# A change to a kernel

A Trainium2 kernel in Tile for eight cores. Each change is traced through the code before it is run; then its result is given, and at the end why.

## The inputs

From the reference program:

~~~python
D_MODEL = 1024
BATCH = 1
SEQ = 256
DEPTH = 1
DEC_BATCH = 1
DEC_SEQ = 2048
PAST_LEN = 128
CONV_WIDTH = D_MODEL // 2
CONV_GROUPS = 8
CONV_TAPS = 3
N_HEADS = 8
QK_NOPE_DIM = 64
QK_ROPE_DIM = 32
V_HEAD_DIM = 64
ATTN_WIDTH = N_HEADS * V_HEAD_DIM
Q_LORA_RANK = 384
KV_LORA_RANK = 256
MIX_WIDTH = CONV_WIDTH + ATTN_WIDTH
ROPE_THETA = 10000.0
Q_BLOCK = 128
NORM_EPS = 1e-6
SPLIT_SIZES = (CONV_WIDTH, CONV_WIDTH, CONV_WIDTH, CONV_WIDTH,
               Q_LORA_RANK, KV_LORA_RANK, QK_ROPE_DIM, ATTN_WIDTH)
IN_WIDTH = 4 * CONV_WIDTH + Q_LORA_RANK + KV_LORA_RANK + QK_ROPE_DIM + ATTN_WIDTH
kernel_name = "hymba_shortconv_mla_sandwich_encoder"
_drawn_inputs = setup_float32
def setup_float32(seed: int = 0) -> dict:
    key = jax.random.key(0)
    ks = jax.random.split(key, 12)
    f32 = jnp.float32
    nrm = lambda k, shp, scale: (jax.random.normal(k, shp, f32) * scale)
    return {
        "x_prompt": nrm(ks[0], (BATCH, SEQ, D_MODEL), 1.0),
        "x_sample": nrm(ks[1], (DEC_BATCH, DEC_SEQ, D_MODEL), 1.0),
        "norm_pre": 1.0 + nrm(ks[2], (DEPTH, D_MODEL), 0.02),
        "w_in": nrm(ks[3], (DEPTH, D_MODEL, IN_WIDTH), D_MODEL ** -0.5),
        "conv_w": nrm(ks[4], (DEPTH, CONV_TAPS, CONV_WIDTH), CONV_TAPS ** -0.5),
        "q_norm": 1.0 + nrm(ks[5], (DEPTH, Q_LORA_RANK), 0.02),
        "w_uq": nrm(ks[6], (DEPTH, Q_LORA_RANK, N_HEADS * (QK_NOPE_DIM + QK_ROPE_DIM)), Q_LORA_RANK ** -0.5),
        "kv_norm": 1.0 + nrm(ks[7], (DEPTH, KV_LORA_RANK), 0.02),
        "w_ukv": nrm(ks[8], (DEPTH, KV_LORA_RANK, N_HEADS * (QK_NOPE_DIM + V_HEAD_DIM)), KV_LORA_RANK ** -0.5),
        "w_out": nrm(ks[9], (DEPTH, MIX_WIDTH, D_MODEL), MIX_WIDTH ** -0.5),
        "norm_post": 1.0 + nrm(ks[10], (DEPTH, D_MODEL), 0.02),
    }
def setup_float32(seed=0):
    import zlib
    import numpy as np
    out = dict(_drawn_inputs(seed))
    spreads = {}
    factors = {'q_norm': 8.0, 'kv_norm': 8.0, 'norm_post': 4.123}
    for name, (base, spread) in spreads.items():
        noise = np.random.default_rng([zlib.crc32(name.encode()), seed]).standard_normal(out[name].shape)
        drawn = base * np.exp(spread * noise) if base else spread * noise
        out[name] = __import__('jax').numpy.asarray(drawn.astype(out[name].dtype))
    for name, factor in factors.items():
        out[name] = (out[name] * factor).astype(out[name].dtype)
    return out
def setup_inputs():
    return {k: jnp.asarray(v).astype(jnp.bfloat16) for k, v in setup_float32(0).items()}
~~~

## The kernel

This version passes the check below. Parts that the changes do not touch are left out, as marked.

~~~python
import math
import numpy as np
import concourse.bass as bass
import concourse.tile as tile
from concourse.libnrt import PhysicalAddress, get_dma_mask_from_physical, logical_to_physical_core_id
from concourse import mybir
F32 = mybir.dt.float32
F16 = mybir.dt.float16
BF = mybir.dt.bfloat16
AF = mybir.ActivationFunctionType
ALU = mybir.AluOpType
AX = mybir.AxisListType
ENG = mybir.EngineType
D = 1024
NT = 292
NK = 290
PO = 258
H = 8
EPS = 1e-6
GROUPS = [list(range(8))]
def input_shard_spec():
    return {}
def _tables():
    inv = 1.0 / (10000.0 ** (np.arange(0, 32, 2, dtype=np.float32) / 32.0))
    tab = np.ones((8, 128, 2 * NT + 1), np.float32)
    for r in range(8):
        pos = np.zeros(NT, np.float32)
        pos[1:257] = r * 256 + np.arange(256)
        pos[259:291] = r * 32 + np.arange(32)
        ang = (pos[None, :] * inv[:, None].astype(np.float32)).astype(np.float32)
        c, s = np.cos(ang), np.sin(ang)
        for j in range(4):
            tab[r, 32 * j : 32 * j + 32, 0:NT] = np.concatenate([c, c])
            tab[r, 32 * j : 32 * j + 32, NT : 2 * NT] = np.concatenate([-s, s])
        if r == 0:
            tab[r, 35, 2 * NT] = 0.0
            tab[r, 1, 2 * NT] = 0.0
        if r == 7:
            tab[r, 0, 2 * NT] = 0.0
            tab[r, 34, 2 * NT] = 0.0
    return tab
def kernel(tc: tile.TileContext, ins: dict, outs: list) -> None:
    nc = tc.nc
    tab_d = nc.inline_tensor(_tables(), name="rope_tab")
    fold_np = np.stack([np.tile(np.eye(32), (4, 4)), np.tile(np.eye(64), (2, 2))], axis=1).astype(np.float32)
    fold_d = nc.inline_tensor(fold_np, name="fold")
    with (
        tc.sbuf_pool(name="cst", bufs=1) as cst,
        tc.sbuf_pool(name="wk", bufs=2) as wk,
        tc.psum_pool(name="ps", bufs=1) as ps,
        tc.manual_schedule(engines={ENG.PE, ENG.Activation, ENG.DVE, ENG.Pool, ENG.SP}),
    ):
        _body(tc, nc, ins, outs, tab_d, fold_d, cst, wk, ps)
def _body(tc, nc, ins, outs, tab_d, fold_d, cst, wk, ps):
    xs, xp = ins["x_sample"], ins["x_prompt"]
    w_in, w_uq, w_ukv, w_out = ins["w_in"], ins["w_uq"], ins["w_ukv"], ins["w_out"]
    y_p, y_s = outs
    state = {}
    def S(dt=F32, shape=None):
        return ps.tile(shape or [128, 512], dt, name="pS", tag="S", bufs=4)
    def Tt(dt=F32, shape=None):
        return ps.tile(shape or [128, 512], dt, name="pT", tag="T", bufs=3)
    def O():
        return ps.tile([128, 512], F32, name="pO", tag="O")
    x_sb = [cst.tile([128, D], BF, name=f"x{i}", tag=f"x{i}") for i in range(3)]
    xpo = cst.tile([128, 256], BF, name="xpo")
    gpo = cst.tile([128, 256], BF, name="gpo")
    fold = cst.tile([128, 2, 128], F32, name="fold")
    gpq = cst.tile([128, 512], BF, name="gpq")
    rows = cst.tile([25, 128], BF, name="rows")
    tab = cst.tile([128, 2 * NT + 1], F32, name="tab")
    ident = cst.tile([128, 128], F16, name="ident")
    ident_b = cst.tile([128, 128], BF, name="ident_b")
    warm = cst.tile([128, 512], BF, name="warm", tag="cv")
    ones256 = cst.tile([128, 128], BF, name="ones256")
    ones128 = cst.tile([128, 128], BF, name="ones128")
    lnc = cst.tile([128, 1], F32, name="lnc")
    def wtile(n, name):
        return cst.tile([128, 8, n], BF, name=name, tag=name)
    wkv, wql = wtile(288, "wkv"), wtile(384, "wql")
    wza, wzc, wu, wc, wb = (wtile(512, nm) for nm in ("wza", "wzc", "wu", "wc", "wb"))
    wukv = cst.tile([128, 2, 1024], BF, name="wukv", tag="wukv")
    wuq = cst.tile([128, 3, 768], BF, name="wuq", tag="wuq")
    wo = cst.tile([128, 8, D], BF, name="wo")
    gpost = cst.tile([128, D], BF, name="gpost")
    def wload(eng, t, c0, c1):
        eng.dma_start(t[:], w_in[0, :, c0:c1].rearrange("(k p) c -> p k c", p=128))
    KT = cst.tile([97, H, NK], F16, name="KT")
    nc.vector.memset(warm[:], 0.0)
    nc.vector.memset(KT[96:97, :, :], 1.0)
    nc.scalar.preload_act_table_set("natural_log_exp_and_others")
    nc.gpsimd.dma_start(rows[0:8, :], ins["norm_pre"][0].rearrange("(k p) -> k p", p=128))
    nc.gpsimd.dma_start(rows[8:11, :], ins["q_norm"][0].rearrange("(k p) -> k p", p=128))
    nc.gpsimd.dma_start(rows[11:13, :], ins["kv_norm"][0].rearrange("(k p) -> k p", p=128))
    nc.gpsimd.dma_start(rows[13:25, :], ins["conv_w"][0].rearrange("t (k p) -> (t k) p", p=128))
    pid = nc.partition_id([ENG.SP])
    pid_a = nc.partition_id([ENG.Activation])
    nc.sync.dma_start(x_sb[0][:], xs[0, bass.ds(pid * 256, 128), :])
    nc.scalar.dma_start(x_sb[1][:], xs[0, bass.ds(pid_a * 256 + 128, 128), :])
    nc.sync.dma_start(x_sb[2][2:34, :], xp[0, bass.ds(pid * 32, 32), :])
    nc.scalar.dma_start(x_sb[2][0:1, :], xs[0, bass.ds((pid_a * 256 + 256) % 2048, 1), :])
    nc.sync.dma_start(x_sb[2][1:2, :], xp[0, bass.ds((pid * 32 + 255) % 256, 1), :])
    nc.scalar.dma_start(x_sb[2][35:36, :], xs[0, bass.ds((pid_a * 256 + 2047) % 2048, 1), :])
    nc.sync.dma_start(x_sb[2][34:35, :], xp[0, bass.ds((pid * 32 + 32) % 256, 1), :])
    wload(nc.sync, wkv, 2432, 2720)
    nc.sync.dma_start(tab[:], tab_d[bass.ds(pid, 1), :, :].rearrange("o p t -> (o p) t"))
    nc.sync.dma_start(wukv[:], w_ukv[0].rearrange("(k p) c -> p k c", p=128))
    wload(nc.sync, wql, 2048, 2432)
    nc.sync.dma_start(wuq[:], w_uq[0].rearrange("(k p) c -> p k c", p=128))
    wload(nc.sync, wza, 2720, 3232)
    wload(nc.sync, wzc, 1536, 2048)
    nc.gpsimd.memset(ident[:], 0.0)
    nc.gpsimd.affine_select(
        out=ident[:], in_=ident[:], compare_op=ALU.not_equal, fill=1.0, base=0, pattern=[[-1, 128]], channel_multiplier=1
    )
    nc.vector.tensor_copy(ident_b[:], ident[:])
    nc.vector.memset(ones256[:], 1.0 / 256)
    nc.vector.memset(ones128[:], 1.0 / 128)
    nc.vector.memset(lnc[:], 0.5 * math.log(3.0) - 0.5 * math.log(96.0))
    V = cst.tile([128, 2, H, 65], BF, name="V")
    Vp = cst.tile([32, H, 65], BF, name="Vp")
    latkv = cst.tile([128, 2, 388], F16, name="latkv")
    sqkv = cst.tile([128, 2, NT], BF, name="sqkv")
    wkp = cst.tile([128, 8, 128], BF, name="wkp", tag="wkp")
    wk_c = cst.tile([128, 2, 512], BF, name="wk_c")
    wqn = cst.tile([128, 3, 512], BF, name="wqn", tag="wqn")
    wqp = cst.tile([128, 3, 2, 256], BF, name="wqp", tag="wqp")
    nc.vector.memset(latkv[:, :, NT:388], 0.0)
    nc.gpsimd.memset(wkp[:, :, 64:128], 0.0)
    nc.gpsimd.memset(V[:, :, :, 64:65], 1.0)
    nc.gpsimd.memset(Vp[:, :, 64:65], 1.0)
    pw = O()
    def spin(n):
        for _ in range(n):
            nc.tensor.matmul(pw[:], warm[:, 0:128], warm[:], start=True, stop=True)
    hT = cst.tile([128, 8, NT], F16, name="hT", tag="hT")
    scal = cst.tile([128, 25], F32, name="scal")
    sq_junk = cst.tile([128, D], BF, name="sq_junk")
    sq_junk2 = cst.tile([128, D], BF, name="sq_junk2", tag="gz")
    ssb = cst.tile([128, 1], F32, name="ssb")
    ssc = cst.tile([128, 1], F32, name="ssc")
    ss3 = [cst.tile([128, 1], F32, name=f"ssx{i}") for i in range(3)]
    ln3 = [cst.tile([128, 1], F32, name=f"lnx{i}") for i in range(3)]
    rs3 = [cst.tile([128, 1], F32, name=f"rsx{i}") for i in range(3)]
    dg3 = [cst.tile([128, 128], F16, name=f"dg{i}", tag=f"y{i}0") for i in range(3)]
    sizes = (128, 128, 36)
    def x_rstd(i):
        n = sizes[i]
        nc.scalar.activation(ln3[i][:n, :], ss3[i][:n, :], AF.Ln, scale=1.0 / D, bias=EPS)
        nc.scalar.activation(rs3[i][:n, :], ln3[i][:n, :], AF.Exp, scale=-0.5)
    def x_sq(i):
        n = sizes[i]
        nc.scalar.activation(sq_junk[:n, :], x_sb[i][:n, :], AF.Square, accum_out=ss3[i][:n, :])
    def x_diag(i):
        n = sizes[i]
        src = identm if i == 2 else ident
        nc.gpsimd.tensor_scalar_mul(dg3[i][:n, :n], src[:n, :n], rs3[i][:n, 0:1])
    def x_t(i):
        n = sizes[i]
        pts = [S()[:].rearrange("p (b t) -> p b t", t=128) for _ in range(2)]
        for k in range(8):
            nc.tensor.matmul(
                pts[k // 4][:, k % 4, 0:n], x_sb[i][:n, k * 128 : (k + 1) * 128], dg3[i][:n, :n],
                start=True, stop=True,
            )
        return pts
    def g_mul(dst, src, k0, k1):
        gb = scal[:, k0:k1].unsqueeze(2)
        nc.vector.tensor_tensor(dst, src, gb.to_broadcast(list(dst.shape)), ALU.mult)
    identm = cst.tile([128, 36], F16, name="identm")
    spin(10)
    pr = Tt(BF, [128, 32])
    nc.tensor.transpose(pr[:, 0:25], rows[:, :], ident_b[0:25, 0:25])
    nc.scalar.activation(sq_junk[:, 0:512], x_sb[0][:, 0:512], AF.Square, accum_out=ss3[0][:])
    nc.vector.scalar_tensor_tensor(
        sq_junk2[:, 0:512], x_sb[0][:, 512:1024], 1.0, x_sb[0][:, 512:1024], ALU.mult, ALU.mult, accum_out=ssb[:]
    )
    nc.vector.tensor_scalar(ssb[:], ssb[:], 1.0 / D, EPS, ALU.mult, ALU.add)
    nc.scalar.activation(ln3[0][:], ss3[0][:], AF.Ln, scale=1.0 / D, bias=ssb[:, 0:1])
    nc.scalar.activation(rs3[0][:], ln3[0][:], AF.Exp, scale=-0.5)
    x_diag(0)
    nc.vector.scalar_tensor_tensor(
        sq_junk2[:, 0:768], x_sb[1][:, 0:768], 1.0, x_sb[1][:, 0:768], ALU.mult, ALU.mult, accum_out=ss3[1][:]
    )
    nc.scalar.activation(sq_junk[:, 768:1024], x_sb[1][:, 768:1024], AF.Square, accum_out=ssc[:])
    nc.vector.tensor_scalar(ss3[1][:], ss3[1][:], 1.0 / D, EPS, ALU.mult, ALU.add)
    nc.scalar.activation(ln3[1][:], ssc[:], AF.Ln, scale=1.0 / D, bias=ss3[1][:, 0:1])
    nc.scalar.activation(rs3[1][:], ln3[1][:], AF.Exp, scale=-0.5)
    nc.vector.tensor_copy(scal[:], pr[:, 0:25])
    x_diag(1)
    pt = x_t(0)
    spin(2)
    g_mul(hT[:, 0:4, 1:129], pt[0], 0, 4)
    g_mul(hT[:, 4:6, 1:129], pt[1][:, 0:2, :], 4, 6)
    for k in (6, 7):
        nc.scalar.activation(hT[:, k, 1:129], pt[1][:, k - 4, :], AF.Copy, scale=scal[:, k : k + 1])
    x_sq(2)
    x_rstd(2)
    pt = x_t(1)
    spin(3)
    g_mul(hT[:, 0:4, 129:257], pt[0], 0, 4)
    g_mul(hT[:, 4:8, 129:257], pt[1], 4, 8)
    nc.gpsimd.tensor_copy(wkp[:, :, 0:32], wkv[:, :, 256:288])
    nc.gpsimd.tensor_copy(wkp[:, :, 32:48], wkv[:, :, 272:288])
    nc.gpsimd.tensor_copy(wkp[:, :, 48:64], wkv[:, :, 256:272])
    nc.gpsimd.tensor_scalar_mul(identm[0:36, :], ident[0:36, 0:36], tab[0:36, 2 * NT : 2 * NT + 1])
    x_diag(2)
    for k in range(2):
        nc.gpsimd.tensor_copy(
            wk_c[:, k, :].rearrange("p (h d) -> p h d", d=64),
            wukv[:, k, :].rearrange("p (h e) -> p h e", e=128)[:, :, 0:64],
        )
    for k in range(3):
        src = wuq[:, k, :].rearrange("p (h e) -> p h e", e=96)
        pe = wqp[:, k, 0, :].rearrange("p (h e) -> p h e", e=32)
        sw = wqp[:, k, 1, :].rearrange("p (h e) -> p h e", e=32)
        nc.gpsimd.tensor_copy(pe, src[:, :, 64:96])
        nc.gpsimd.tensor_copy(sw[:, :, 0:16], src[:, :, 80:96])
        nc.gpsimd.tensor_copy(sw[:, :, 16:32], src[:, :, 64:80])
    def proj(out, w, c):
        for k in range(8):
            nc.tensor.matmul(out, w[:, k, c * 128 : (c + 1) * 128], hT[:, k, :], start=(k == 0), stop=(k == 7))
    rk = cst.tile([128, NT], F32, name="rk")
    mq = cst.tile([128, NT], F32, name="mq")
    latq = cst.tile([128, 3, NT], F16, name="latq")
    sqq = cst.tile([128, 3, NT], BF, name="sqq")
    kr = cst.tile([32, 2, NT], F32, name="kr")
    kpe = cst.tile([32, NT], F16, name="kpe")
    pkv = [S(), S()]
    def proj_kv(c, t0, t1):
        for k in range(8):
            nc.tensor.matmul(
                pkv[c][:, t0:t1], wkv[:, k, c * 128 : (c + 1) * 128], hT[:, k, t0:t1], start=(k == 0), stop=(k == 7)
            )
    proj_kv(0, 1, 257)
    pt = x_t(2)
    for e in range(2):
        k0, k1 = 4 * e, 4 * e + 4
        g_mul(hT[:, k0:k1, 257:292], pt[e][:, :, 0:35], k0, k1)
        g_mul(hT[:, k0:k1, 0:1], pt[e][:, :, 35:36], k0, k1)
    proj_kv(1, 1, 257)
    proj_kv(0, 257, NT)
    proj_kv(1, 257, NT)
    for k in range(2):
        nc.scalar.activation(sqkv[:, k, 1:NT], pkv[k][:, 1:NT], AF.Square)
    pkp = S()
    proj(pkp[:, 0:NT], wkp, 0)
    nc.vector.tensor_tensor(kr[:, 0, :], pkp[0:32, 0:NT], tab[0:32, 0:NT], ALU.mult)
    nc.vector.tensor_tensor(kr[:, 1, :], pkp[32:64, 0:NT], tab[32:64, NT : 2 * NT], ALU.mult)
    pss = O()
    for k in range(2):
        nc.tensor.matmul(pss[:, 1:NT], ones256[:], sqkv[:, k, 1:NT], start=(k == 0), stop=(k == 1))
    nc.scalar.activation(rk[:, 1:NT], pss[:, 1:NT], AF.Ln, bias=EPS)
    nc.scalar.activation(rk[:, 1:NT], rk[:, 1:NT], AF.Exp, scale=-0.5)
    pqs = [Tt()[:, 0:NT], Tt()[:, 0:NT]]
    for k in range(2):
        proj(pqs[k], wql, k)
        nc.scalar.activation(sqq[:, k, :], pqs[k], AF.Square)
    for k in range(2):
        nc.vector.scalar_tensor_tensor(
            latkv[:, k, 1:NT], pkv[k][:, 1:NT], scal[:, 11 + k : 12 + k], rk[:, 1:NT], ALU.mult, ALU.mult
        )
    nc.vector.tensor_tensor(kpe[:], kr[:, 0, :], kr[:, 1, :], ALU.add)
    nc.vector.tensor_copy(KT[64:96, :, :], kpe[:, 1 : 1 + NK].unsqueeze(1).to_broadcast([32, H, NK]))
    def k_up(jj):
        pk = [S(), S()]
        for j2 in range(2):
            j = 2 * jj + j2
            for k in range(2):
                nc.tensor.matmul(
                    pk[j2][:, 1:NT], wk_c[:, k, j * 128 : (j + 1) * 128], latkv[:, k, 1:NT],
                    start=(k == 0), stop=(k == 1),
                )
        for j2 in range(2):
            for e in range(2):
                dst, src = KT[0:64, 4 * jj + 2 * j2 + e, :], pk[j2][64 * e : 64 * e + 64, 1 : 1 + NK]
                if jj:
                    nc.scalar.activation(dst, src, AF.Copy)
                else:
                    nc.vector.tensor_copy(dst, src)
    def v_up(j, p):
        o = (1, 129, 259)[j]
        for k in range(2):
            nc.tensor.matmul(
                p[:, :], latkv[:, k, o : o + 128],
                wukv[:, k, :].rearrange("p (h e) -> p h e", e=128)[:, :, 64:128],
                start=(k == 0), stop=(k == 1),
            )
    k_up(0)
    k_up(1)
    KTa = cst.tile([97, 8, H, NK], F16, name="KTa")
    Va = cst.tile([128, 8, 2, H, 65], BF, name="Va")
    Vpa = cst.tile([128, 2, H, 65], BF, name="Vpa")
# ... lines 294 to 298 left out
    )
    wload(nc.gpsimd, wu, 0, 512)
    for k in range(3):
        src = wuq[:, k, :].rearrange("p (h e) -> p h e", e=96)
        nc.gpsimd.tensor_copy(wqn[:, k, :].rearrange("p (h d) -> p h d", d=64), src[:, :, 0:64])
    pqs.append(Tt()[:, 0:NT])
    proj(pqs[2], wql, 2)
    nc.scalar.activation(sqq[:, 2, :], pqs[2], AF.Square)
    pza = [S(), S()]
    proj(pza[0][:, 0:NT], wza, 0)
    pssq = O()
    for k in range(3):
        nc.tensor.matmul(pssq[:, 0:NT], ones128[:], sqq[:, k, :], start=(k == 0), stop=(k == 2))
    nc.scalar.activation(mq[:], pssq[:, 0:NT], AF.Ln, bias=3 * EPS)
    nc.scalar.activation(mq[:], mq[:], AF.Exp, scale=-0.5, bias=lnc[:, 0:1])
    for k in range(3):
        nc.vector.scalar_tensor_tensor(
            latq[:, k, :], pqs[k], scal[:, 8 + k : 9 + k], mq[:], ALU.mult, ALU.mult
        )
    proj(pza[1][:, 0:NT], wza, 1)
    gz = cst.tile([128, 4, NT], BF, name="gz", tag="gz")
    gc = cst.tile([128, 4, NT], BF, name="gc")
    for e in range(2):
        nc.scalar.activation(gz[:, e, :], pza[e][:, 0:NT], AF.Silu)
    QT = cst.tile([97, H, NK], F16, name="QT")
    rab = cst.tile([128, 2, 2, NT], F16, name="rab", tag="rab")
    ra, rb = rab[:, 0], rab[:, 1]
    mixT = cst.tile([128, 8, NK], BF, name="mixT")
    tap = cst.tile([128, 3, NK], F32, name="tap", tag="wqp")
    cu = cst.tile([128, 4, NT], BF, name="cu", tag="wkp")
    cv = cst.tile([128, 4, NK], BF, name="cv", tag="cv")
    u_sb = cst.tile([128, 4, NT], BF, name="u_sb")
    def q_pe(e, dst, t0):
        for j in range(2):
            p = S()
            for k in range(3):
                nc.tensor.matmul(
                    p[:, 0:NT], wqp[:, k, e, j * 128 : j * 128 + 128], latq[:, k, :], start=(k == 0), stop=(k == 2)
                )
            nc.vector.tensor_tensor(dst[:, j, :], p[:, 0:NT], tab[:, t0 : t0 + NT], ALU.mult)
    def q_nope(jj):
        pp = [Tt(), Tt()] if jj else [S(), S()]
        for j2 in range(2):
            j = 2 * jj + j2
            for k in range(3):
                nc.tensor.matmul(
                    pp[j2][:, 0:NT], wqn[:, k, j * 128 : j * 128 + 128], latq[:, k, :], start=(k == 0), stop=(k == 2)
                )
        for j2 in range(2):
            for e in range(2):
                dst, src = QT[0:64, 4 * jj + 2 * j2 + e, :], pp[j2][64 * e : 64 * e + 64, 1 : 1 + NK]
                if jj:
                    nc.scalar.activation(dst, src, AF.Copy)
                else:
                    nc.vector.tensor_copy(dst, src)
    def gate(w, dst, j, alloc):
        p = alloc()
        proj(p[:, 0:NT], w, j)
        nc.scalar.activation(dst[:, j, :], p[:, 0:NT], AF.Silu)
    def conv_u(j):
        p = Tt()
        proj(p[:, 0:NT], wu, j)
        nc.scalar.activation(u_sb[:, j, :], p[:, 0:NT], AF.Copy)
    def proj_mm2(out, w, c):
        for k in range(8):
            mm2(out, w[:, k, c * 128 : (c + 1) * 128], hT[:, k, :], start=(k == 0), stop=(k == 7))
    def conv_c(j):
        p = S()
        proj(p[:, 0:NT], wc, j)
        wt = [scal[:, 13 + 4 * t + j : 14 + 4 * t + j] for t in range(3)]
        nc.vector.tensor_tensor(cu[:, j, :], p[:, 0:NT], u_sb[:, j, :], ALU.mult)
        for t in range(3):
            nc.gpsimd.tensor_scalar_mul(tap[:, t, :], cu[:, j, t : t + NK], wt[t])
        nc.gpsimd.tensor_add(tap[:, 0, :], tap[:, 0, :], tap[:, 1, :])
        nc.gpsimd.tensor_add(tap[:, 0, :], tap[:, 0, :], tap[:, 2, :])
        nc.gpsimd.tensor_mul(cv[:, j, :], tap[:, 0, :], gc[:, j, 1 : 1 + NK])
    def conv_b(j):
        p = S()
        (proj if j < 2 else proj_mm2)(p[:, 0:NT], wb, j)
        nc.vector.tensor_tensor(mixT[:, j, :], p[:, 1 : 1 + NK], cv[:, j, :], ALU.mult)
    gate(wza, gz, 2, S)
    gate(wza, gz, 3, S)
    q_pe(0, ra, 0)
    q_pe(1, rb, NT)
    for h in range(H):
        sl = slice(32 * (h % 4), 32 * (h % 4) + 32)
        (nc.vector if h < 4 else nc.gpsimd).tensor_tensor(
            QT[64:96, h, :], ra[sl, h // 4, 1 : 1 + NK], rb[sl, h // 4, 1 : 1 + NK], ALU.add
        )
    pv0, pv1, pv2 = Tt(), Tt(), S()
    v_up(0, pv0)
    v_up(1, pv1)
    v_up(2, pv2)
    nc.scalar.activation(V[:, 0, :, 0:64], pv0[:, :].rearrange("p (h d) -> p h d", d=64), AF.Copy)
    nc.scalar.activation(V[:, 1, :, 0:64], pv1[:, :].rearrange("p (h d) -> p h d", d=64), AF.Copy)
    nc.vector.tensor_copy(Vp[:, :, 0:64], pv2[0:32, :].rearrange("p (h d) -> p h d", d=64))
    m = cc.remote_dma_broadcast_einops(
# ... lines 396 to 398 left out
    m += cc.remote_dma_broadcast_einops(
        Vpa[:].rearrange("p a h d -> p a (h d)"), Vp[:].rearrange("p h d -> p (h d)"),
        remote_sem=cc.sems[1], repeat="R (a p) f -> S (R p) a f", sizes={"a": 2},
    )
    wload(nc.gpsimd, wc, 1024, 1536)
    wload(nc.gpsimd, wb, 512, 1024)
    nc.gpsimd.dma_start(wo[:], w_out[0].rearrange("(k p) c -> p k c", p=128))
    nc.gpsimd.dma_start(gpost[:], ins["norm_post"][0].partition_broadcast(128))
    nc.gpsimd.memset(fold[0:1, 0, 0:1], 0.0)
    nc.sync.dma_start(fold[:], fold_d[:, :, :])
    for j in range(4):
        js = slice(256 * j, 256 * j + 256)
        nc.sync.dma_start(xpo[32 * j : 32 * j + 32, :], xp[0, bass.ds(pid * 32, 32), js])
        nc.sync.dma_start(gpo[32 * j : 32 * j + 32, :], ins["norm_post"][0][js].partition_broadcast(32))
    xq2 = cst.tile([128, 2, 512], BF, name="xq2", tag="x1")
    xq = [xq2[:, 0], xq2[:, 1]]
    for e in range(2):
        es, eq = slice(512 * e, 512 * e + 512), slice(64 * e, 64 * e + 64)
        for j in range(2):
            nc.sync.dma_start(xq[j][eq, :], xs[0, bass.ds(pid * 256 + 128 + 64 * j, 64), es])
        nc.sync.dma_start(gpq[eq, :], ins["norm_post"][0][es].partition_broadcast(64))
    cc.wait_inc(cc.sems[0], n, acquire=[KTa[:]])
    cc.wait_inc(cc.sems[1], m, acquire=[Va[:], Vpa[:]])
    gather.__exit__(None, None, None)
    q_nope(0)
    q_nope(1)
    gate(wzc, gc, 0, Tt)
    gate(wzc, gc, 1, Tt)
    n = 16
    units = [[(h, 0, 128, 0)] for h in range(H)]
# ... lines 429 to 431 left out
    att_all = cst.tile([128, 3, 512], BF, name="att_all", tag="wukv")
    att = [att_all[:, 0, 0:256], att_all[:, 0, 256:512], att_all[:, 1, 0:256], att_all[:, 1, 256:512]]
    att_p = att_all[0:32, 2]
    PTa = cst.tile([128, 2, 16, 128], BF, name="PTa", tag="wza")
    PTb = cst.tile([128, 16, 128], BF, name="PTb", tag="wql")
    PTs = [PTa[:, 0], PTa[:, 1], PTb[:]]
    PT = {}
    def mm2(out, lhsT, rhs, start=True, stop=True):
        for c in (0, 64):
            nc.tensor.matmul(
                out[c : c + 64, :], lhsT[:, c : c + 64], rhs, start=start, stop=stop,
                tile_position=(0, c), skip_group_check=True,
            )
    def s_pass(i, c):
        if c == 0:
            state[i] = wk.tile([128, 4], F32, name="nm2", bufs=6)
        nm2 = state[i]
        p = S()
        for h, q, nq, o in units[i]:
            nc.tensor.matmul(
                p[o : o + nq, :], QT[0:96, h, q : q + nq], KTa[0:96, 2 * c : 2 * c + 2, h, 0:256],
                start=True, stop=True, tile_position=(0, o), skip_group_check=True,
            )
        nc.vector.tensor_reduce(nm2[:, c : c + 1], p[:], AX.X, ALU.max, negate=True)
        if c == 3:
            nm = wk.tile([128, 1], F16, name="nm", bufs=6)
            nc.vector.tensor_reduce(nm[:], nm2[:], AX.X, ALU.min)
            state[i] = nm
    def row(i):
        h, q, nq, _ = units[i][0]
        nh = len(units[i])
        pm = Tt()[:, 0:128]
        if i < 8:
            nc.tensor.matmul(pm, state[i][:, 0:1].to_broadcast([128, 128]), ident[:], start=True, stop=True)
        else:
            nc.tensor.matmul(
                pm[64:128, :], state[i][:, 0:1].to_broadcast([128, 64]), ident[:], start=True, stop=True,
                tile_position=(0, 64), skip_group_check=True,
            )
        dst, src = QT[96:97, h : h + 2 * nh - 1 : 2, q : q + nq], pm[96:97, :].rearrange("p (h q) -> p h q", q=nq)
        if i < 13:
            nc.scalar.activation(dst, src, AF.Copy)
        else:
            nc.vector.tensor_copy(dst, src)
    def st_pass(i, c):
        pt = PTs[i % 3]
        PT[i] = pt
        p = Tt()
        for e in range(4):
            kt = 4 * c + e
            r, hf = kt // 2, kt % 2
            for h, q, nq, o in units[i]:
                (nc.tensor.matmul if i < 8 else mm2)(
                    p[:, e * 128 + o : e * 128 + o + nq], KTa[0:97, r, h, hf * 128 : hf * 128 + 128],
                    QT[0:97, h, q : q + nq], start=True, stop=True,
                )
        nc.scalar.activation(
            pt[:, 4 * c : 4 * c + 4, :], p[:].rearrange("p (k q) -> p k q", q=128), AF.Exp
        )
    def norm(g, ob, s0, s1):
        rc = wk.tile([128, 4], F32, name="rc")
        nc.vector.reciprocal(rc[:, s0:s1], ob[:, :, 64])
        nc.vector.tensor_tensor(
            att[g].rearrange("p (h d) -> p h d", d=64)[:, s0:s1, :],
            ob[:, :, 0:64], rc[:, s0:s1].unsqueeze(2).to_broadcast([128, s1 - s0, 64]), ALU.mult,
        )
    def pv(i, half):
# ... lines 499 to 501 left out
        if half == 0 and i == n - 1:
            state["o"] = S()[:, 0:65].rearrange("p (h d) -> p h d", d=65)
        ob, pt, slot = state["o"], PT[i], 0 if i == n - 1 else hh
        for kt in range(8 * half, 8 * half + 8):
            for h, q, nq, o in units[i]:
                nc.tensor.matmul(
                    ob[o : o + nq, slot, :], pt[:, kt, o : o + nq], Va[:, kt // 2, kt % 2, h, :],
                    start=(kt == 0), stop=(kt == 15), tile_position=(0, o), skip_group_check=True,
                )
        if half == 1:
# ... lines 512 to 517 left out
    def att_t(g, blocks=(0, 1)):
        pm = S(BF, [128, 2, 128])
        for e in blocks:
            if g == 0:
                nc.tensor.transpose(pm[:, e, :], att[g][:, e * 128 : (e + 1) * 128], ident_b[:])
            else:
                for c in (0, 64):
                    nc.tensor.transpose(
                        pm[c : c + 64, e, :], att[g][:, e * 128 + c : e * 128 + c + 64], ident_b[:],
                        tile_position=(0, c),
                    )
        e0, e1 = blocks[0], blocks[-1] + 1
        if g < 2:
            ms, qs, gs, src = slice(4 + 2 * g, 6 + 2 * g), slice(0, 128), slice(1, 129), pm[:]
        else:
            ms, q = slice(4 + 2 * e0, 4 + 2 * e1), 128 + 64 * (g - 2)
            qs, gs = slice(q, q + 64), slice(q + 1, q + 65)
            src = pm[:, e0:e1, :].rearrange("p e (x q) -> p (e x) q", q=64)
        nc.vector.tensor_tensor(
            mixT[:, ms, qs], src, gz[:, ms.start - 4 : ms.stop - 4, gs], ALU.mult
        )
    KTp = cst.tile([97, 2, H, 128], F16, name="KTp", tag="wuq")
# ... lines 540 to 545 left out
    def p_s():
        p = S()[:]
        for h in range(H):
            nc.tensor.matmul(
                p[(h % 4) * 32 : (h % 4) * 32 + 32, (h // 4) * 256 : (h // 4) * 256 + 256],
                QT[0:96, h, PO : PO + 32], KTa[0:96, :, h, PO : PO + 32],
                start=True, stop=True, tile_position=(0, (h % 4) * 32), skip_group_check=True,
            )
        nm = cst.tile([128, 2], F16, name="nmp")
        nc.vector.tensor_reduce(nm[:], p.rearrange("p (g k) -> p g k", g=2), AX.X, ALU.max, negate=True)
        pst["nm"] = nm
    def p_row():
        pm = Tt()
        for g in range(2):
            nc.tensor.matmul(
                pm[:, g * 128 : g * 128 + 128], pst["nm"][:, g : g + 1].to_broadcast([128, 128]), ident[:],
                start=True, stop=True,
            )
        nc.scalar.activation(
            QT[96:97, :, PO : PO + 32], pm[96:97, 0:256].rearrange("p (h q) -> p h q", q=32), AF.Copy
        )
    def p_st():
        p = Tt()
        for a in range(2):
            for h in range(H):
                i = a * 8 + h
                nc.tensor.matmul(
                    p[:, i * 32 : i * 32 + 32], KTp[0:97, a, h, :],
                    QT[0:97, h, PO : PO + 32], start=True, stop=True,
                )
        ptp = cst.tile([128, 16, 32], BF, name="ptp")
        nc.scalar.activation(ptp[:], p[:].rearrange("p (k q) -> p k q", q=32), AF.Exp)
        pst["pt"] = ptp
    def p_pv():
# ... lines 580 to 586 left out
        rc = cst.tile([32, 2, 4], F32, name="rcp")
# ... lines 588 to 594 left out
    def p_t():
        pm = S(BF, [128, 4, 32])
        for c in range(4):
            nc.tensor.transpose(pm[:, c, :], att_p[:, c * 128 : (c + 1) * 128], ident_b[0:32, 0:32])
        nc.vector.tensor_tensor(
            mixT[:, 4:8, PO : PO + 32], pm[:], gz[:, :, PO + 1 : PO + 33], ALU.mult
        )
    Y0 = [cst.tile([128, 512], BF, name=f"Y0{e}", tag=f"y{e}0") for e in range(2)]
    Yq = [cst.tile([128, 512], BF, name=f"Yq{e}", tag=f"yq{e}") for e in range(2)]
    Y2 = cst.tile([128, 256], BF, name="Y2", tag="y20")
    Ya0 = [cst.tile([128, 8, 512], BF, name=f"Ya0{e}", tag=("wu", "wc")[e]) for e in range(2)]
    Yaq = [cst.tile([128, 8, 512], BF, name=f"Yaq{e}", tag=("wb", "wzc")[e]) for e in range(2)]
    Ya2 = cst.tile([128, 7, 256], BF, name="Ya2", tag="wkv")
    yt = [cst.tile([128, D], BF, name=f"yt{i}", tag=("wqn", "wqp", "rab")[i]) for i in range(3)]
    p0, ss0 = [], []
    def out_mm(e):
        p = S()
        for k in range(8):
            mm2(p, mixT[:, k, 0:128], wo[:, k, e * 512 : e * 512 + 512], start=(k == 0), stop=(k == 7))
        p0.append(p)
    def out_sq(e):
        ss0.append(wk.tile([128, 1], F32, name=f"sso{e}"))
        nc.scalar.activation(sq_junk[:, e * 512 : e * 512 + 512], p0[e][:], AF.Square, accum_out=ss0[e][:])
    def out_norm():
        bias = wk.tile([128, 1], F32, name="bias")
        lnv = wk.tile([128, 1], F32, name="lnv")
        rstd = wk.tile([128, 1], F32, name="rstd")
        nc.vector.tensor_scalar(bias[:], ss0[0][:], 1.0 / D, EPS, ALU.mult, ALU.add)
        nc.scalar.activation(lnv[:], ss0[1][:], AF.Ln, scale=1.0 / D, bias=bias[:, 0:1])
        nc.scalar.activation(rstd[:], lnv[:], AF.Exp, scale=-0.5)
        for e in range(2):
            t, es = yt[0][:, e * 512 : e * 512 + 512], slice(e * 512, e * 512 + 512)
            nc.vector.scalar_tensor_tensor(t, p0[e][:], rstd[:, 0:1], gpost[:, es], ALU.mult, ALU.mult)
            nc.vector.tensor_tensor(Y0[e][:], t, x_sb[0][:, es], ALU.add)
    pq = {}
    def q_mm(j, ks):
        if j not in pq:
            pq[j] = [S()[:, 0:256] for _ in range(2)]
        for c in range(2):
            for k in ks:
                for e in range(2):
                    nc.tensor.matmul(
                        pq[j][c][64 * e : 64 * e + 64, :], mixT[:, k, 128 + 64 * j : 192 + 64 * j],
                        wo[:, k, e * 512 + c * 256 : e * 512 + c * 256 + 256],
                        start=(k == 0), stop=(k == 7), tile_position=(0, 64 * e), skip_group_check=True,
                    )
    def q_sq(j):
        ss = wk.tile([128, 2], F32, name="ssq")
        for c in range(2):
            nc.scalar.activation(
                sq_junk[:, 256 * c : 256 * c + 256], pq[j][c], AF.Square, accum_out=ss[:, c : c + 1]
            )
        pst["ssq"] = ss
    def q_norm(j):
        pf = Tt()
        for c in range(2):
            mm2(pf[:, 0:1], fold[:, 1, :], pst["ssq"][:, c : c + 1], start=(c == 0), stop=(c == 1))
        lnv = wk.tile([128, 1], F32, name="lnv")
        rstd = wk.tile([128, 1], F32, name="rstd")
        nc.scalar.activation(lnv[:], pf[:, 0:1], AF.Ln, scale=1.0 / D, bias=EPS)
        nc.scalar.activation(rstd[:], lnv[:], AF.Exp, scale=-0.5)
        for c in range(2):
            t, cs = yt[1][:, 512 * j + 256 * c : 512 * j + 256 * c + 256], slice(256 * c, 256 * c + 256)
            nc.vector.scalar_tensor_tensor(t, pq[j][c], rstd[:, 0:1], gpq[:, cs], ALU.mult, ALU.mult)
            nc.vector.tensor_tensor(Yq[j][:, cs], t, xq[j][:, cs], ALU.add)
    def p_out():
        p = S()[:, 0:256]
        for k in range(8):
            for j in range(4):
                nc.tensor.matmul(
                    p[32 * j : 32 * j + 32, :], mixT[:, k, PO : PO + 32], wo[:, k, 256 * j : 256 * j + 256],
                    start=(k == 0), stop=(k == 7), tile_position=(0, 32 * j), skip_group_check=True,
                )
        ss = wk.tile([128, 1], F32, name="sso0")
        nc.scalar.activation(sq_junk[:, 0:256], p, AF.Square, accum_out=ss[:])
        pst["po"], pst["ss"] = p, ss
    def p_norm():
        pf = Tt()
        nc.tensor.matmul(pf[:, 0:1], fold[:, 0, :], pst["ss"][:], start=True, stop=True)
        lnv = wk.tile([128, 1], F32, name="lnv")
        rstd = wk.tile([128, 1], F32, name="rstd")
        nc.scalar.activation(lnv[:], pf[:, 0:1], AF.Ln, scale=1.0 / D, bias=EPS)
        nc.scalar.activation(rstd[:], lnv[:], AF.Exp, scale=-0.5)
        t = yt[2][:, 0:256]
        nc.vector.scalar_tensor_tensor(t, pst["po"], rstd[:, 0:1], gpo[:], ALU.mult, ALU.mult)
        nc.vector.tensor_tensor(Y2[:], t, xpo[:], ALU.add)
# ... lines 681 to 685 left out
        def at(j):
            for f in late.get((i, j), ()):
                f()
        def ahead(c):
            if i + 3 < n:
                s_pass(i + 3, c)
# ... lines 692 to 748 left out
    with tc.collective(replica_groups=GROUPS, shared_outs=shared, sems=6) as cc2:
# ... lines 750 to 765 left out
        for arm in tc.SwitchCoreId([ENG.Pool, ENG.SP]):
# ... lines 767 to 771 left out
            if rank == 0:
                inc = sum(bin(m).count("1") for m in masks[1:])
                cc2.wait_entry_barrier(synchronizes=shared)
                for i, c, w, sem in pieces:
                    es = slice(c % 512, c % 512 + w)
                    if i == 0:
                        own(ys[i, :, 0, c : c + w], Y0[c // 512][:, es])
                        dst = Ya0[c // 512][:, 0:7, es]
                        cc2.wait_inc(cc2.sems[sem], inc, acquire=[dst])
                        store(ys[i, :, 1:8, c : c + w], dst)
                    elif i < 3:
                        for e in range(2):
                            own(yq[1 + i, e, :, 0, es], Yq[i - 1][64 * e : 64 * e + 64, es])
                        dst = Yaq[i - 1][:, 0:7, es]
                        cc2.wait_inc(cc2.sems[sem], inc, acquire=[dst])
                        for e in range(2):
                            store(yq[1 + i, e, :, 1:8, es], Yaq[i - 1][64 * e : 64 * e + 64, 0:7, es])
# ... lines 789 to 808 left out
~~~

## The check

Each version is built for the chip and then run in the instruction-level simulator with its race detector on. The run must end, and the outputs must be finite and agree with the reference within bounds. A version can fail by a data race, a semaphore race, a deadlock, NaN or inf, wrong values, a read of memory that it has not written, or a refusal by the build. The simulator fills memory that was never written with NaN and refuses most reads of bytes that still belong to an earlier tile. Tile gives a tile its slot at its first write; tiles of one tag take their slots in the order in which the code first writes them, while other ready work may be reordered; a deadlock over slots is found when the kernel is built. The race detector takes semaphore waits and drains, with what follows from them, as order. Queue order serves between TensorE's matmuls and transposes, except in the row-tile case below; on another engine it does not order a compute instruction's write after an earlier compute instruction's read, whatever the distance. It also counts as data races, when nothing orders them, two engines on one PSUM bank and 32-partition quadrant, reads included; two matmuls from different row tiles of one tiling mode into one bank and quadrant; and two Pool instructions in which different Q7 cores both read or both write the same 16 partitions, the cores being counted from each operand's start partition. A wait on an engine's compute instruction covers its earlier compute instructions. Most reads of SBUF or PSUM bytes last written under another tensor's name are refused, padding included.

## Change 1, to the kernel above

~~~diff
--- before.py
+++ after.py
@@ -22,7 +22,8 @@
     return {}
 def _tables():
     inv = 1.0 / (10000.0 ** (np.arange(0, 32, 2, dtype=np.float32) / 32.0))
-    tab = np.ones((8, 128, 2 * NT + 1), np.float32)
+    tab = np.ones((8, 128, 2 * NT), np.float32)
+    mask = np.zeros((8, 36), np.float32)
     for r in range(8):
         pos = np.zeros(NT, np.float32)
         pos[1:257] = r * 256 + np.arange(256)
@@ -33,15 +34,17 @@
             tab[r, 32 * j : 32 * j + 32, 0:NT] = np.concatenate([c, c])
             tab[r, 32 * j : 32 * j + 32, NT : 2 * NT] = np.concatenate([-s, s])
         if r == 0:
-            tab[r, 35, 2 * NT] = 0.0
-            tab[r, 1, 2 * NT] = 0.0
+            mask[r, 35] = -1000.0
+            mask[r, 1] = -1000.0
         if r == 7:
-            tab[r, 0, 2 * NT] = 0.0
-            tab[r, 34, 2 * NT] = 0.0
-    return tab
+            mask[r, 0] = -1000.0
+            mask[r, 34] = -1000.0
+    return tab, mask
 def kernel(tc: tile.TileContext, ins: dict, outs: list) -> None:
     nc = tc.nc
-    tab_d = nc.inline_tensor(_tables(), name="rope_tab")
+    tab_np, mask_np = _tables()
+    tab_d = nc.inline_tensor(tab_np, name="rope_tab")
+    mask_d = nc.inline_tensor(mask_np, name="mask")
     fold_np = np.stack([np.tile(np.eye(32), (4, 4)), np.tile(np.eye(64), (2, 2))], axis=1).astype(np.float32)
     fold_d = nc.inline_tensor(fold_np, name="fold")
     with (
@@ -50,8 +53,8 @@
         tc.psum_pool(name="ps", bufs=1) as ps,
         tc.manual_schedule(engines={ENG.PE, ENG.Activation, ENG.DVE, ENG.Pool, ENG.SP}),
     ):
-        _body(tc, nc, ins, outs, tab_d, fold_d, cst, wk, ps)
-def _body(tc, nc, ins, outs, tab_d, fold_d, cst, wk, ps):
+        _body(tc, nc, ins, outs, tab_d, mask_d, fold_d, cst, wk, ps)
+def _body(tc, nc, ins, outs, tab_d, mask_d, fold_d, cst, wk, ps):
     xs, xp = ins["x_sample"], ins["x_prompt"]
     w_in, w_uq, w_ukv, w_out = ins["w_in"], ins["w_uq"], ins["w_ukv"], ins["w_out"]
     y_p, y_s = outs
@@ -68,7 +71,7 @@
     fold = cst.tile([128, 2, 128], F32, name="fold")
     gpq = cst.tile([128, 512], BF, name="gpq")
     rows = cst.tile([25, 128], BF, name="rows")
-    tab = cst.tile([128, 2 * NT + 1], F32, name="tab")
+    tab = cst.tile([128, 2 * NT], F32, name="tab")
     ident = cst.tile([128, 128], F16, name="ident")
     ident_b = cst.tile([128, 128], BF, name="ident_b")
     warm = cst.tile([128, 512], BF, name="warm", tag="cv")
@@ -95,17 +98,19 @@
     nc.gpsimd.dma_start(rows[13:25, :], ins["conv_w"][0].rearrange("t (k p) -> (t k) p", p=128))
     pid = nc.partition_id([ENG.SP])
     pid_a = nc.partition_id([ENG.Activation])
+    mask = cst.tile([36, 1], F32, name="mask")
     nc.sync.dma_start(x_sb[0][:], xs[0, bass.ds(pid * 256, 128), :])
     nc.scalar.dma_start(x_sb[1][:], xs[0, bass.ds(pid_a * 256 + 128, 128), :])
-    nc.sync.dma_start(x_sb[2][2:34, :], xp[0, bass.ds(pid * 32, 32), :])
+    nc.scalar.dma_start(x_sb[2][2:34, :], xp[0, bass.ds(pid_a * 32, 32), :])
+    nc.sync.dma_start(x_sb[2][1:2, :], xp[0, bass.ds((pid * 32 + 255) % 256, 1), :])
     nc.scalar.dma_start(x_sb[2][0:1, :], xs[0, bass.ds((pid_a * 256 + 256) % 2048, 1), :])
-    nc.sync.dma_start(x_sb[2][1:2, :], xp[0, bass.ds((pid * 32 + 255) % 256, 1), :])
+    nc.sync.dma_start(x_sb[2][34:35, :], xp[0, bass.ds((pid * 32 + 32) % 256, 1), :])
     nc.scalar.dma_start(x_sb[2][35:36, :], xs[0, bass.ds((pid_a * 256 + 2047) % 2048, 1), :])
-    nc.sync.dma_start(x_sb[2][34:35, :], xp[0, bass.ds((pid * 32 + 32) % 256, 1), :])
     wload(nc.sync, wkv, 2432, 2720)
+    nc.sync.dma_start(mask[:], mask_d[bass.ds(pid, 1), :].rearrange("o p -> p o"))
+    wload(nc.sync, wql, 2048, 2432)
+    nc.sync.dma_start(wukv[:], w_ukv[0].rearrange("(k p) c -> p k c", p=128))
     nc.sync.dma_start(tab[:], tab_d[bass.ds(pid, 1), :, :].rearrange("o p t -> (o p) t"))
-    nc.sync.dma_start(wukv[:], w_ukv[0].rearrange("(k p) c -> p k c", p=128))
-    wload(nc.sync, wql, 2048, 2432)
     nc.sync.dma_start(wuq[:], w_uq[0].rearrange("(k p) c -> p k c", p=128))
     wload(nc.sync, wza, 2720, 3232)
     wload(nc.sync, wzc, 1536, 2048)
@@ -133,78 +138,69 @@
     def spin(n):
         for _ in range(n):
             nc.tensor.matmul(pw[:], warm[:, 0:128], warm[:], start=True, stop=True)
+    xT = cst.tile([128, 8, NT], BF, name="xT", tag="QT")
     hT = cst.tile([128, 8, NT], F16, name="hT", tag="hT")
+    wkvg = cst.tile([128, 8, 256], F16, name="wkvg", tag="mixT")
     scal = cst.tile([128, 25], F32, name="scal")
+    rB = cst.tile([128, NT], F16, name="rB")
     sq_junk = cst.tile([128, D], BF, name="sq_junk")
     sq_junk2 = cst.tile([128, D], BF, name="sq_junk2", tag="gz")
     ssb = cst.tile([128, 1], F32, name="ssb")
-    ssc = cst.tile([128, 1], F32, name="ssc")
-    ss3 = [cst.tile([128, 1], F32, name=f"ssx{i}") for i in range(3)]
-    ln3 = [cst.tile([128, 1], F32, name=f"lnx{i}") for i in range(3)]
-    rs3 = [cst.tile([128, 1], F32, name=f"rsx{i}") for i in range(3)]
-    dg3 = [cst.tile([128, 128], F16, name=f"dg{i}", tag=f"y{i}0") for i in range(3)]
+    ss3 = cst.tile([128, 3], F32, name="ss3")
+    ss3b = cst.tile([128, 3], BF, name="ss3b")
+    ln3 = cst.tile([128, 3], F32, name="ln3")
+    rs3 = cst.tile([128, 3], F16, name="rs3")
+    eps_id = cst.tile([128, 128], BF, name="eps_id")
+    nc.gpsimd.memset(ss3[:], 1.0)
+    nc.gpsimd.tensor_scalar_mul(eps_id[:], ident[:], EPS / D)
     sizes = (128, 128, 36)
-    def x_rstd(i):
-        n = sizes[i]
-        nc.scalar.activation(ln3[i][:n, :], ss3[i][:n, :], AF.Ln, scale=1.0 / D, bias=EPS)
-        nc.scalar.activation(rs3[i][:n, :], ln3[i][:n, :], AF.Exp, scale=-0.5)
     def x_sq(i):
         n = sizes[i]
-        nc.scalar.activation(sq_junk[:n, :], x_sb[i][:n, :], AF.Square, accum_out=ss3[i][:n, :])
-    def x_diag(i):
-        n = sizes[i]
-        src = identm if i == 2 else ident
-        nc.gpsimd.tensor_scalar_mul(dg3[i][:n, :n], src[:n, :n], rs3[i][:n, 0:1])
+        nc.scalar.activation(sq_junk[:n, :], x_sb[i][:n, :], AF.Square, accum_out=ss3[:n, i : i + 1])
     def x_t(i):
         n = sizes[i]
-        pts = [S()[:].rearrange("p (b t) -> p b t", t=128) for _ in range(2)]
+        p = S(BF, [128, 8, 128])
         for k in range(8):
+            nc.tensor.transpose(p[:, k, 0:n], x_sb[i][:n, k * 128 : (k + 1) * 128], ident_b[:n, :n])
+        if i < 2:
+            for k in (0, 4):
+                nc.vector.tensor_copy(xT[:, k : k + 4, 1 + 128 * i : 129 + 128 * i], p[:, k : k + 4, :])
+        else:
+            nc.vector.tensor_copy(xT[:, :, 257:292], p[:, :, 0:35])
+            nc.vector.tensor_copy(xT[:, :, 0:1], p[:, :, 35:36])
+    def bcast(out, col, idm, start):
+        for i, (c, t0, t1) in enumerate(((1, 0, 128), (129, 0, 128), (257, 0, 35), (0, 35, 36))):
+            i, n = min(i, 2), sizes[min(i, 2)]
             nc.tensor.matmul(
-                pts[k // 4][:, k % 4, 0:n], x_sb[i][:n, k * 128 : (k + 1) * 128], dg3[i][:n, :n],
-                start=True, stop=True,
-            )
-        return pts
-    def g_mul(dst, src, k0, k1):
-        gb = scal[:, k0:k1].unsqueeze(2)
-        nc.vector.tensor_tensor(dst, src, gb.to_broadcast(list(dst.shape)), ALU.mult)
-    identm = cst.tile([128, 36], F16, name="identm")
-    spin(10)
-    pr = Tt(BF, [128, 32])
-    nc.tensor.transpose(pr[:, 0:25], rows[:, :], ident_b[0:25, 0:25])
-    nc.scalar.activation(sq_junk[:, 0:512], x_sb[0][:, 0:512], AF.Square, accum_out=ss3[0][:])
+                out[:, c : c + t1 - t0], col[:n, i : i + 1].to_broadcast([n, 128]), idm[:n, t0:t1],
+                start=start, stop=True, skip_group_check=True,
+            )
+    spin(8)
+    nc.scalar.activation(sq_junk[:, 0:512], x_sb[0][:, 0:512], AF.Square, accum_out=ss3[:, 0:1])
     nc.vector.scalar_tensor_tensor(
         sq_junk2[:, 0:512], x_sb[0][:, 512:1024], 1.0, x_sb[0][:, 512:1024], ALU.mult, ALU.mult, accum_out=ssb[:]
     )
-    nc.vector.tensor_scalar(ssb[:], ssb[:], 1.0 / D, EPS, ALU.mult, ALU.add)
-    nc.scalar.activation(ln3[0][:], ss3[0][:], AF.Ln, scale=1.0 / D, bias=ssb[:, 0:1])
-    nc.scalar.activation(rs3[0][:], ln3[0][:], AF.Exp, scale=-0.5)
-    x_diag(0)
-    nc.vector.scalar_tensor_tensor(
-        sq_junk2[:, 0:768], x_sb[1][:, 0:768], 1.0, x_sb[1][:, 0:768], ALU.mult, ALU.mult, accum_out=ss3[1][:]
-    )
-    nc.scalar.activation(sq_junk[:, 768:1024], x_sb[1][:, 768:1024], AF.Square, accum_out=ssc[:])
-    nc.vector.tensor_scalar(ss3[1][:], ss3[1][:], 1.0 / D, EPS, ALU.mult, ALU.add)
-    nc.scalar.activation(ln3[1][:], ssc[:], AF.Ln, scale=1.0 / D, bias=ss3[1][:, 0:1])
-    nc.scalar.activation(rs3[1][:], ln3[1][:], AF.Exp, scale=-0.5)
+    x_t(0)
+    x_sq(1)
+    spin(1)
+    pr = Tt(BF, [128, 32])
+    nc.tensor.transpose(pr[:, 0:25], rows[:, :], ident_b[0:25, 0:25])
+    x_t(1)
+    x_sq(2)
+    spin(1)
+    x_t(2)
     nc.vector.tensor_copy(scal[:], pr[:, 0:25])
-    x_diag(1)
-    pt = x_t(0)
+    for k in range(8):
+        nc.vector.tensor_scalar_mul(wkvg[:, k, :], wkv[:, k, 0:256], scal[:, k : k + 1])
     spin(2)
-    g_mul(hT[:, 0:4, 1:129], pt[0], 0, 4)
-    g_mul(hT[:, 4:6, 1:129], pt[1][:, 0:2, :], 4, 6)
-    for k in (6, 7):
-        nc.scalar.activation(hT[:, k, 1:129], pt[1][:, k - 4, :], AF.Copy, scale=scal[:, k : k + 1])
-    x_sq(2)
-    x_rstd(2)
-    pt = x_t(1)
-    spin(3)
-    g_mul(hT[:, 0:4, 129:257], pt[0], 0, 4)
-    g_mul(hT[:, 4:8, 129:257], pt[1], 4, 8)
+    nc.gpsimd.tensor_add(ss3[:, 0:1], ss3[:, 0:1], ssb[:])
+    nc.scalar.activation(ln3[:], ss3[:], AF.Ln, scale=1.0 / D, bias=EPS)
+    nc.scalar.activation(rs3[:, 0:2], ln3[:, 0:2], AF.Exp, scale=-0.5)
+    nc.scalar.activation(rs3[0:36, 2:3], ln3[0:36, 2:3], AF.Exp, scale=-0.5, bias=mask[:, 0:1])
+    nc.gpsimd.tensor_copy(ss3b[:], ss3[:])
     nc.gpsimd.tensor_copy(wkp[:, :, 0:32], wkv[:, :, 256:288])
     nc.gpsimd.tensor_copy(wkp[:, :, 32:48], wkv[:, :, 272:288])
     nc.gpsimd.tensor_copy(wkp[:, :, 48:64], wkv[:, :, 256:272])
-    nc.gpsimd.tensor_scalar_mul(identm[0:36, :], ident[0:36, 0:36], tab[0:36, 2 * NT : 2 * NT + 1])
-    x_diag(2)
     for k in range(2):
         nc.gpsimd.tensor_copy(
             wk_c[:, k, :].rearrange("p (h d) -> p h d", d=64),
@@ -227,30 +223,37 @@
     kr = cst.tile([32, 2, NT], F32, name="kr")
     kpe = cst.tile([32, NT], F16, name="kpe")
     pkv = [S(), S()]
-    def proj_kv(c, t0, t1):
+    for c in range(2):
         for k in range(8):
             nc.tensor.matmul(
-                pkv[c][:, t0:t1], wkv[:, k, c * 128 : (c + 1) * 128], hT[:, k, t0:t1], start=(k == 0), stop=(k == 7)
-            )
-    proj_kv(0, 1, 257)
-    pt = x_t(2)
-    for e in range(2):
-        k0, k1 = 4 * e, 4 * e + 4
-        g_mul(hT[:, k0:k1, 257:292], pt[e][:, :, 0:35], k0, k1)
-        g_mul(hT[:, k0:k1, 0:1], pt[e][:, :, 35:36], k0, k1)
-    proj_kv(1, 1, 257)
-    proj_kv(0, 257, NT)
-    proj_kv(1, 257, NT)
-    for k in range(2):
-        nc.scalar.activation(sqkv[:, k, 1:NT], pkv[k][:, 1:NT], AF.Square)
+                pkv[c][:, 0:NT], wkvg[:, k, c * 128 : (c + 1) * 128], xT[:, k, :], start=(k == 0), stop=(k == 7)
+            )
+        if c == 0:
+            pb = Tt()
+            bcast(pb, rs3, ident, True)
+            nc.scalar.activation(rB[:], pb[:, 0:NT], AF.Copy)
+    for k0 in (0, 4):
+        nc.vector.tensor_tensor(
+            hT[:, k0 : k0 + 4, :], xT[:, k0 : k0 + 4, :], rB[:].unsqueeze(1).to_broadcast([128, 4, NT]), ALU.mult
+        )
+        if k0 == 0:
+            nc.scalar.activation(sqkv[:, 0, :], pkv[0][:, 0:NT], AF.Square)
+        for k in range(k0, k0 + 4):
+            if k in (2, 3, 7):
+                nc.scalar.activation(hT[:, k, :], hT[:, k, :], AF.Copy, scale=scal[:, k : k + 1])
+            else:
+                nc.vector.tensor_scalar_mul(hT[:, k, :], hT[:, k, :], scal[:, k : k + 1])
+        if k0 == 0:
+            nc.scalar.activation(sqkv[:, 1, :], pkv[1][:, 0:NT], AF.Square)
     pkp = S()
     proj(pkp[:, 0:NT], wkp, 0)
     nc.vector.tensor_tensor(kr[:, 0, :], pkp[0:32, 0:NT], tab[0:32, 0:NT], ALU.mult)
     nc.vector.tensor_tensor(kr[:, 1, :], pkp[32:64, 0:NT], tab[32:64, NT : 2 * NT], ALU.mult)
     pss = O()
     for k in range(2):
-        nc.tensor.matmul(pss[:, 1:NT], ones256[:], sqkv[:, k, 1:NT], start=(k == 0), stop=(k == 1))
-    nc.scalar.activation(rk[:, 1:NT], pss[:, 1:NT], AF.Ln, bias=EPS)
+        nc.tensor.matmul(pss[:, 0:NT], ones256[:], sqkv[:, k, :], start=(k == 0), stop=False, skip_group_check=True)
+    bcast(pss, ss3b, eps_id, False)
+    nc.scalar.activation(rk[:, 1:NT], pss[:, 1:NT], AF.Ln, bias=EPS * EPS)
     nc.scalar.activation(rk[:, 1:NT], rk[:, 1:NT], AF.Exp, scale=-0.5)
     pqs = [Tt()[:, 0:NT], Tt()[:, 0:NT]]
     for k in range(2):
~~~

### Trace

**Step 1. Hunks in order.**
- `_tables`: `tab` loses its last column. `mask` (8, 36) holds 0 or -1000.
- `kernel`, `_body`: `mask_d` is passed in.
- Tile `tab` becomes 2·292 F32. New tile `mask` [36,1]. The DMAs are reordered, and row block 2:34 moves to the Activation queue.
- New tiles `xT` (tag "QT"), `wkvg` (tag "mixT"), `rB`, `ss3`, `ss3b`, `ln3`, `rs3`, `eps_id`. Gone are `ssc`, nine [128,1] tiles, `dg3` and `identm`.
- `x_t` becomes eight bf16 transposes into one S bank. `bcast` is new.
- The kv projection uses raw `xT` and `wkvg`. `hT` is scaled afterwards. `pss` gains an epsilon term.

**Step 2. Mask.** Rank 0 marks rows 35 and 1, rank 7 marks rows 0 and 34, as before. `bias=mask[:, 0:1]` gives exp(-0.5·ln - 1000) = 0, which F16 holds. The DMA writes all 36 rows, and the Exp reads `ln3[0:36, 2:3]`. The other columns use no mask. Values agree.

**Step 3. Transposes.** For i=0, k=0..7 fill 8·128·2 = 2048 B, one bank, in the input dtype. The Trainium skill's PSUM page says a 2-byte transpose writes pairs as words. Counts 128 and 36 are even, and every start is a multiple of 256 B, so each element lands properly. The copies write `xT` columns 1..128, 129..256, 257..291 and 0, which is all 292. The first copy follows all eight transposes in program order and Tile serializes same-bank pairs, so the copy cannot collide with k=4..7.

**Step 4. PSUM slots.** S has four: `x_t` takes 0, 1, 2, `pkv[0]` takes 3, `pkv[1]` takes 0 and `pkp` takes 1. The earlier users end with DVE copies that need no later PE work. T: `pr` 0, `pb` 1, `pqs` 2 and then 0 after `scal` is copied. O: the last `spin` precedes `pss`. No cycle.

**Step 5. `bcast` by hand.** (1,0,128): i=0, n=128, columns 1..128. (129,0,128): columns 129..256. (257,0,35): n=36, columns 257..291. The last trip has i=3, and `min(i, 2)` makes it 2: column 0 from row 35. In `pb`, each `start=True` clears bits but not data, and no column is accumulated twice. All row ranges start at row 0, so there is no pair of different row tiles of one mode. `rs3` rows 36..127 of column 2 are unwritten, but n=36 never reads them.

**Step 6. `pss`.** k=0 starts over 0:NT, k=1 adds, then `bcast(pss, ss3b, eps_id, False)` adds where bits are set. With raw r and s = ss/D + EPS, the wanted divisor is sqrt(mean r² + EPS·s). The added terms are EPS/D·ss and the bias EPS², so the formula is exact. BF holds 9.8e-10.

**Step 7. Do unmasked halo columns of `pkv` reach a result?** `latkv` now holds halo values at 257, 258 and 291. Keys are read at `0:256` and `PO : PO + 32`, hence source columns 1..256 and 259..290. Halo columns feed no printed use. `hT`, which feeds the conv, is multiplied by masked `rB`.

**Step 8. Statistics.** `nc.gpsimd.memset(ss3[:], 1.0)` fills rows 36..127 of column 2 before Ln reads [128,3]. Activation writes columns 0, 1, 2; Pool adds `ssb`, then Ln reads. Each crosses engines on a tracked tile. The Pool operands of these statistics all start at partition 0, so each core keeps its own 16 partitions.

**Step 9. `hT` and engine legality.** `hT` is multiplied by `rB`, then scaled in place: DVE for k=0,1,4,5,6, Activation for k=2,3,7. Each in-place range overlaps itself exactly. No Pool operand is PSUM. The BF×F16 matmul pairing occurred before (`wkv` with `hT`). `tab` has no remaining reader of column 2·NT in the printed lines.

**Step 10. Shared tags.** `xT` needs 4672 B against 4640 for `QT`. `xT` is last read by the `hT` multiply, before any `QT` write. `wkvg` (4096 B) is last read by `pkv`, before `mixT`. First-write order is sound.

**Step 11. Is there space?** The total is near the limit, so bytes per partition, padded to 32 B, tags at their maximum:
- x0..x2 6144; xpo, gpo 1024; fold 1024; gpq 1024; rows 256; tab 2336; two identities 512; cv 2336; ones 512; lnc 32. Sum 15200.
- wkv 4608, wql 6144, five at 8192, wukv 4096, wuq 4608, wo 16384, gpost 2048. Sum 94048.
- KT 4640, V 2080, Vp 1056, latkv 1568, sqkv 1184, wkp 2336, wk_c 2048, wqn 3072, wqp 3488 (as `tap`). Sum 115520.
- hT 4672, scal 128, sq_junk 2048, gz 2336, y00/y10/y20 2560, rk and mq 2368, latq and sqq 3520, kr 2336, kpe 608. Sum 136096.
- KTa 37120, Va 16640, Vpa 2080, QT 4672, rab 2336, mixT 4640, gc 2336, u_sb 2336, yq 2048, nmp 32, ptp 1024, rcp 32. Sum 211392.
- mask 32, rB 608, eps_id 256, and ssb, ss3, ss3b, ln3, rs3 160. Sum 212448.
- `wk`: nm2 192, nm 192, and seven two-slot tags (rc, sso0, sso1, bias, lnv, rstd, ssq) 448. Sum 213280.

The Trainium skill's SBUF page gives 224 - 16 = about 208 KiB, 212992 B. The excess is 288 B.

**Step 12. Does that count contradict the passing code?** Before: no mask, rB, eps_id, ss3, ss3b, ln3 or rs3 (-1024), but ssc and nine statistics tiles (+320), identm (+96), tab 2368 (+32), QT 4640 (-32). That gives 212672, 320 B inside. The net growth of 608 B is larger than that slack. Left-out lines can add tiles but not remove any. Unpadded, the new sum would be roughly 212250 and would fit, so the finding rests on the 32-byte padding and on the limit being exactly 208 KiB.

**Step 13. Weighing.** Arithmetic, masks, banks, slots and order close. The one open fault is space: `rB` and `eps_id` have no shared tag, and the pools come to 213280 B against 212992. It would be met at build, before any instruction runs. The forecast is a build refusal for lack of SBUF, with real doubt because the margin is a few hundred bytes.

Verdict before the run: the build refuses it (chance of passing: 42 in 100).

### Result

The version was refused by the build.

~~~text
ValueError: Not enough space for pool "wk" with 0.8125 kb per partition, max_allocated=0 in MemoryType.SB. There was 0.375 kb per partition left
Pool allocated at kernel.py:62
~~~

## Trying a fix

Step 11 found this: its `wk` count, 832 B, is the message's 0.8125 kb; 0.375 kb left is 384 B, so 448 B are missing. `rB`, added untagged, costs 608 B. Tag "y00", vacated by `dg3`, covers it with the 1024 B that `Y0[0]` needs later.

~~~diff
--- before.py
+++ after.py
@@ -143,5 +143,5 @@
     wkvg = cst.tile([128, 8, 256], F16, name="wkvg", tag="mixT")
     scal = cst.tile([128, 25], F32, name="scal")
-    rB = cst.tile([128, NT], F16, name="rB")
+    rB = cst.tile([128, NT], F16, name="rB", tag="y00")
     sq_junk = cst.tile([128, D], BF, name="sq_junk")
     sq_junk2 = cst.tile([128, D], BF, name="sq_junk2", tag="gz")
~~~

The patch returns 608 B, so 992 B are left against the 832 B of `wk`, with 160 B spare; step 12's net growth of 608 B is cancelled exactly. The last readers of `rB` are the two `hT` multiplies, long before `Y0[0]` is first written, so the slot brings no cycle. What remains is a second fault hidden by the refusal, in the new statistics, `bcast` accumulation or the DMA of `mask`; each traces clean. Chance of passing: 84 in 100.

The patched version passed the check.

The pass confirms that `rB` in the "y00" slot makes the pools fit; the patched version was not run on a chip. The patch cures the fault for the check. The forecast's "What remains is a second fault" did not come about. Nothing of the change is lost: `Y0[0]` only waits for the `hT` multiplies, which come long before it. `eps_id`, 256 B and untagged, could share "y10" in the same way.

## Why change 1 failed

The rule is that all SBUF pools open at the same time must fit in one SBUF partition. The message states the shortage; the limit of about 208 KiB is the SBUF page's. Before the change the kernel had 160 B to spare, and that spare protected it, while the change adds a net 608 B. Sharing is sound because the short-lived tile is last read before the larger tile of its tag is first written.

On a chip. The build refuses this version, so no program exists and nothing reaches a chip.

The trace in hindsight. Step 11 decided it, by adding the pools up in bytes against 208 KiB. Its printed items recount to 212448 B for `cst` and 832 B for `wk`.

Step 11, "The excess is 288 B", is false: the message gives 832 - 384 = 448 B. Step 12, "320 B inside", is false: 448 B missing less 608 B of growth leaves 160 B. Step 13's "213280 B against 212992" repeats the first. All three are off by 160 B, which the printed tiles do not account for if the limit is exactly 212992 B.

Step 12's growth of 608 B is right, and the pass of the patched version, whose total is that of the kernel before the change, agrees with it. The result settles the doubt in step 12 about the 32-byte padding: the message's 0.8125 KB is the padded figure.

To carry over. When a change adds tiles without a shared tag to a kernel that nearly fills SBUF, add up the padded bytes of new, grown and removed tiles and compare the net growth with the spare; a short-lived tile can take the tag of a larger one that is first written after its last read.
